# A change to a kernel

A Trainium2 kernel in Tile for eight cores. Each change is traced through the code before it is run; then its result is given, and at the end why.

## The inputs

From the reference program:

~~~python
D_MODEL = 1024
BATCH = 1
SEQ = 512
DEPTH = 2
GRID_W = 64
CTX_LEN = 256
EPS = 1e-6
RNN_WIDTH = D_MODEL
RNN_BLOCKS = 16
RNN_BLOCK = RNN_WIDTH // RNN_BLOCKS
CONV_W = 4
CONV_PAD_L = 2
LRU_C = 8.0
SGU_WIDTH = D_MODEL
SGU_CHUNK = 128
SGU_GROUPS = 8
SGU_GROUP_CH = SGU_WIDTH // SGU_GROUPS
N_HEADS = 16
N_KV_HEADS = 4
Q_PER_KV = N_HEADS // N_KV_HEADS
HEAD_DIM = 64
D_ATTN = N_HEADS * HEAD_DIM
WINDOW = 128
ATT_BLOCK = 128
BAND = ATT_BLOCK + 2 * WINDOW
ATT_SCALE = HEAD_DIM ** -0.5
ROPE_BASE = 10000.0
ROPE_FREQS = HEAD_DIM // 4
N_BRANCH = 3
D_FF = 4 * D_MODEL
OFF_A = 0
OFF_B = OFF_A + RNN_WIDTH
OFF_Q = OFF_B + 2 * SGU_WIDTH
OFF_K = OFF_Q + D_ATTN
OFF_V = OFF_K + N_KV_HEADS * HEAD_DIM
OFF_G = OFF_V + N_KV_HEADS * HEAD_DIM
IN_WIDTH = OFF_G + N_BRANCH * D_MODEL
kernel_name = 'hybrid_prefix_diffusion_block'
_first_inputs = setup_float32
_narrow_inputs = setup_float32
~~~

The reference program's inputs, by name, type and shape, before any split over the cores:

~~~text
x: bfloat16 [1, 512, 1024]
c: bfloat16 [1, 1024]
ctx: bfloat16 [1, 256, 1024]
c_ctx: bfloat16 [1024]
w_mod: bfloat16 [2, 1024, 6144]
b_mod: bfloat16 [2, 6144]
g_norm1: bfloat16 [2, 1024]
w_in: bfloat16 [2, 1024, 7680]
conv_w: bfloat16 [2, 4, 1024]
conv_b: bfloat16 [2, 1024]
lru_wa: bfloat16 [2, 2, 16, 64, 64]
lru_ba: bfloat16 [2, 2, 1024]
lru_wx: bfloat16 [2, 2, 16, 64, 64]
lru_bx: bfloat16 [2, 2, 1024]
lru_lambda: bfloat16 [2, 2, 1024]
sgu_ln_g: bfloat16 [2, 1024]
sgu_ln_b: bfloat16 [2, 1024]
sgu_w: bfloat16 [2, 8, 128, 128]
sgu_b: bfloat16 [2, 8, 128]
q_norm_g: bfloat16 [2, 64]
k_norm_g: bfloat16 [2, 64]
sink: bfloat16 [2, 16]
w_branch: bfloat16 [2, 3, 1024, 1024]
w_out: bfloat16 [2, 1024, 1024]
g_norm2: bfloat16 [2, 1024]
w_ff1: bfloat16 [2, 1024, 4096]
w_ff2: bfloat16 [2, 4096, 1024]
~~~

## The kernel

This version passes the check below. Parts that the changes do not touch are left out, as marked.

~~~python
import math
import numpy as np
import ml_dtypes
import concourse.bass as bass
import concourse.tile as tile
from concourse import mybir
BF = mybir.dt.bfloat16
F32 = mybir.dt.float32
I32 = mybir.dt.int32
ACT = mybir.ActivationFunctionType
ALU = mybir.AluOpType
AX = mybir.AxisListType
CORES = ("core_a", "core_b", "hbm")
GROUPS = [list(range(8))]
D = 1024
EPS = 1e-6
NEG = -1e30
GSET, NSET, ESET = "gelu_apprx_tanh_and_others", "natural_log_exp_and_others", "exp_and_others"
# ... lines 19 to 54 left out
def _consts():
    ident = np.eye(128, dtype=np.float32)
# ... lines 57 to 63 left out
    tok, q = pp // 4, pp % 4
# ... lines 65 to 76 left out
        self.name, self.n, self.nt = name, n, n // 128
class Tok:
    def __init__(self, name, seq, off, xi):
        self.name, self.seq, self.off, self.xi = name, seq, off, xi
        self.sl = slice(off, off + 256)
def kernel(tc, ins, outs):
    nc = tc.nc
    out = outs[0]
    V, S, P, T = nc.vector, nc.scalar, nc.gpsimd, nc.tensor
    SY = nc.sync
    X = Seq("x", 512)
    C = Seq("c", 256)
    X0, X1, TC = Tok("x0", X, 0, 0), Tok("x1", X, 256, 0), Tok("c", C, 0, 1)
    pid = nc.sync.partition_id()
    ET = mybir.EngineType
    MAN = {ET.PE, ET.Activation, ET.DVE}
# ... lines 93 to 95 left out
    def phase(name):
        p = S.preload_act_table_set(name)
        for i in ph["ins"] + ([ph["pre"]] if ph["pre"] is not None else []):
            tc.add_manual_dep(p.ins, i.name, order_only, reason="act table")
        ph["pre"], ph["ins"] = p.ins, []
    def actf(o, i, f, **k):
        r = S.activation(o, i, f, **k)
        if f in TABLED:
            tc.add_manual_dep(r.ins, ph["pre"].name, order_only, reason="act table")
            ph["ins"].append(r.ins)
        return r
    def bcast(o, i, sname, **k):
        with tc.collective(replica_groups=GROUPS, shared_outs=[o], sems=1, stream=sname) as cc:
            (r,) = cc.sems
            inc = cc.remote_dma_broadcast_einops(o, i, remote_sem=r, **k)
            cc.wait_inc(r, inc, acquire=[o])
    def rscatter(o, i, sname, pat):
        with tc.collective(replica_groups=GROUPS, shared_outs=[o], shared_ins=[i], sems=1, stream=sname) as cc:
            (r,) = cc.sems
            inc = cc.remote_dma_broadcast_einops(o, i, remote_sem=r, reduce=pat, op=ALU.add)
            cc.wait_inc(r, inc, acquire=[o], acquire_for_writing=[i])
# ... lines 117 to 124 left out
    ):
        def mmt():
            return mmp.tile([128, 512], F32, name="mm")
        def trt():
            return mmt()[:].bitcast(BF)
        cc2 = cst.tile([128, 2], BF, name="cc2")
        SY.dma_start(out=cc2[:, 0:1], in_=ins["c"][0].rearrange("(p o) -> p o", o=1))
        SY.dma_start(out=cc2[:, 1:2], in_=ins["c_ctx"][:].rearrange("(p o) -> p o", o=1))
        sync_dep = mybir.DependencyInfo(mybir.DependencyClass.Sync, mybir.DependencyReason.DATA)
        paced = []
        def bulk(dst, src, after=None):
            d = SY.dma_start(out=dst, in_=src)
            if len(paced) > 2:
                tc.add_manual_dep(d.ins, paced[-3].name, sync_dep, reason="pace")
            if after is not None:
                tc.add_manual_dep(d.ins, after.name, sync_dep, reason="pace")
            paced.append(d.ins)
            return d
        wmA = act.tile([128, 2 * D], BF, name="P4", bufs=3)
        bulk(wmA[:], ins["w_mod"][0, :, 0:2 * D])
        xin = {}
        for tk in (TC, X0, X1):
# ... lines 147 to 151 left out
        SY.dma_start(out=ctab[:], in_=nc.inline_tensor(_consts(), name="ctabd")[:])
        ident, mleft, mright, ones = ctab[:, 0:128], ctab[:, 128:256], ctab[:, 256:384], ctab[:, 384:512]
# ... lines 154 to 158 left out
        sel16 = cst.tile([16, 512], BF, name="sel16")
# ... lines 160 to 163 left out
        SY.dma_start(out=prow[18:22, :], in_=ins["lru_lambda"][:].rearrange("l k c -> (l k) c"))
        SY.dma_start(out=prow[0:8, :], in_=ins["conv_w"][:].rearrange("l k c -> (l k) c"))
        SY.dma_start(out=prow[8:10, :], in_=ins["conv_b"][:])
        SY.dma_start(out=prow[10:14, :], in_=ins["lru_ba"][:].rearrange("l k c -> (l k) c"))
        SY.dma_start(out=prow[14:18, :], in_=ins["lru_bx"][:].rearrange("l k c -> (l k) c"))
        SY.dma_start(out=prow[22:24, :], in_=ins["sgu_ln_g"][:])
        rows = cst.tile([128, 128], BF, name="rows")
        SY.dma_start(out=rows[0:96, :], in_=ins["b_mod"][:].rearrange("l (k c) -> (l k) c", c=128))
        SY.dma_start(out=rows[96:112, :], in_=ins["g_norm1"][:].rearrange("l (k c) -> (l k) c", k=8))
        SY.dma_start(out=rows[112:128, :], in_=ins["g_norm2"][:].rearrange("l (k c) -> (l k) c", k=8))
# ... lines 174 to 187 left out
        def load_win(l):
            w = ins["w_in"]
            wtok = wts.tile([128, 8, 384], BF, name="wtok")
            wch = wts.tile([128, 5, 8, 128], BF, name="wch")
# ... lines 192 to 198 left out
            ld(wtok[:, :, 0:128], pid * 128 + 3072, 128)
            ld(wtok[:, :, 256:384], pid * 128 + 2048, 128)
            if l == 0:
                load_consts3()
            ld(wch[:, 1], pid * 128 + 1024, 128)
            for b in range(3):
                ld(wch[:, 2 + b], pid * 128 + 4608 + 1024 * b, 128)
            return wtok, wch
        def load_rest(l):
            wb = wts.tile([128, 3, 8, 128], BF, name="wb")
            for b in range(3):
                bulk(wb[:, b], ins["w_branch"][l, b].rearrange("(k p) c -> p k c", p=128))
            wo = wts.tile([128, D], BF, name="wo")
            bulk(wo[:], ins["w_out"][l])
            f1 = wts.tile([128, 8, 512], BF, name="f1")
            bulk(f1[:], ins["w_ff1"][l].rearrange("(k p) c -> p k c", p=128))
            f2 = wts.tile([128, 4, D], BF, name="f2")
            bulk(f2[:], ins["w_ff2"][l].rearrange("(k p) c -> p k c", p=128))
            return wb, wo, f1, f2
        W = {}
        W["wtok"], W["wch"] = load_win(0)
        epst = cst.tile([128, 1], F32, name="epst")
        V.memset(epst[:], EPS)
        tiny = cst.tile([128, 1], F32, name="tiny")
        V.memset(tiny[:], 1e-18)
        lnh = cst.tile([128, 1], F32, name="lnh")
        V.memset(lnh[:], math.log(0.5))
        mods = [{}, {}]
        colt = cst.tile([128, 128], F32, name="colt")
        bcol, gcol = colt[:, 0:96], colt[:, 96:128]
        def mod_part(l, w0, nw, wsrc):
            ps = mmt()
            for i in range(nw):
                t, off = wsrc(w0 + i)
                for k in range(8):
                    T.matmul(ps[:, (i * 8 + k) * 4:(i * 8 + k) * 4 + 4], t[:, off * D + k * 128:off * D + (k + 1) * 128], c4[:], start=True, stop=True)
            pm = modp.tile([128, 16 * nw], F32, name=f"pm{nw}")
            V.tensor_reduce(pm[:].rearrange("p (a i) -> p a i", i=2), ps[:, 0:nw * 32].rearrange("p (a j i) -> p a i j", j=2, i=2), AX.X, ALU.add)
            mg = modp.tile([128, 8, 16 * nw], F32, name=f"mg{nw}")
            bcast(mg[:], pm[:], "m", repeat="R p f -> S p R f")
            def finish():
                ms = modp.tile([128, nw * 8, 2], F32, name=f"ms{nw}")
                V.tensor_reduce(ms[:].rearrange("p a i -> p (a i)"), mg[:].rearrange("p r f -> p f r"), AX.X, ALU.add)
                c0 = l * 48 + w0 * 8
                V.tensor_tensor(ms[:], ms[:], bcol[:, c0:c0 + nw * 8].unsqueeze(2).to_broadcast([128, nw * 8, 2]), ALU.add)
                for i in range(nw):
                    w = w0 + i
                    mv = ms[:, i * 8:i * 8 + 8, :]
                    if w in (1, 4):
                        o2 = l * 8 + (0 if w == 1 else 16)
                        V.scalar_tensor_tensor(mv, mv, 1.0, gcol[:, o2:o2 + 8].unsqueeze(2).to_broadcast([128, 8, 2]), ALU.add, ALU.mult)
                    if w in (2, 5):
                        mb = modp.tile([128, 16], BF, name="mb", bufs=2)
                        V.tensor_copy(mb[:], mv.rearrange("p k i -> p (k i)"))
                        pt = trt()
                        T.transpose(pt[0:16, 0:128], mb[:], ident)
                        mr = modp.tile([16, 128], BF, name="mr", bufs=2)
                        V.tensor_copy(mr[:], pt[0:16, 0:128])
                        pg = mmt()
                        for j in range(4):
                            T.matmul(pg[:, j * 128:(j + 1) * 128], sel16[:, j * 128:(j + 1) * 128], mr[:], start=True, stop=True)
                        mt = modp.tile([128, 2, 256], F32, name=f"mod{w}")
                        S.copy(mt[:].rearrange("p i n -> p (i n)"), pg[:])
                        mods[l][w] = mt
                    else:
                        mods[l][w] = mv
            return finish
        def sumsq(tk, src):
            jk = wk.tile([128, 256], F32, name="jk")
            ss = wk.tile([128, 1], F32, name="ss", bufs=3)
            actf(jk[:], src[:], ACT.Square, accum_out=ss[:])
            return ss
        def rstd2(ss):
            ps = mmt()
            T.matmul(ps[:, 0:1], msum, ss[:], start=True, stop=True)
            rst = wk.tile([128, 1], F32, name="rst", bufs=3)
            actf(rst[:], ps[:, 0:1], ACT.Ln, bias=epst[:], scale=1.0 / D)
            actf(rst[:], rst[:], ACT.Exp, scale=-0.5)
            dgr = wk.tile([128, 128], F32, name="dgr", bufs=3)
            V.tensor_scalar(dgr[:], sel4, rst[:], None, ALU.mult)
            return dgr
        def rstd_of(tk):
            return rstd2(sumsq(tk, xr[tk]))
        xr = {}
        hTs = {}
        def norm_ag(tk, A, B, dgr=None):
            if dgr is None:
                dgr = rstd_of(tk)
            pt = mmt()
            for hf in range(2):
                T.matmul(pt[:, hf * 128:(hf + 1) * 128], xr[tk][:, hf * 128:(hf + 1) * 128], dgr[:], start=True, stop=True)
            pv = pt[:, 0:256].rearrange("p (h q t) -> p q h t", h=2, q=4)
            tm = wk.tile([128, 8, 32], F32, name="tm")
            hs = act.tile([128, 8, 32], BF, name=f"hs{tk.name}")
            bc = lambda a: a[:, :, tk.xi:tk.xi + 1].to_broadcast([128, 8, 32])
            V.tensor_tensor(tm[:].rearrange("p (q h) t -> p q h t", h=2), pv, bc(A).rearrange("p (q h) t -> p q h t", h=2), ALU.mult)
            V.tensor_tensor(hs[:], tm[:], bc(B), ALU.add)
            sq = tk.seq
            if tk.off == 0:
                hTs[sq] = act.tile([128, 8, sq.n], BF, name=f"hT{sq.name}")
            hT = hTs[sq]
            bcast(hT[:, :, tk.sl].rearrange("p k (r t) -> p k r t", r=8), hs[:], tk.name, repeat="R p k t -> S p k R t")
        phase(GSET)
# ... lines 302 to 304 left out
        with tc.manual_schedule(engines=MAN):
# ... lines 306 to 314 left out
            for tk in (TC, X0, X1):
                sss[tk] = sumsq(tk, xin[tk])
                xr[tk] = act.tile([128, 256], F32, name=f"xr{tk.name}")
# ... lines 318 to 327 left out
            t1 = cst.tile([128, 4], F32, name="t1")
# ... lines 329 to 340 left out
            n1 = cst.tile([128, 4], F32, name="n1")
# ... lines 342 to 346 left out
        def consts_sp():
# ... lines 348 to 363 left out
        def consts_late():
# ... lines 365 to 371 left out
            pt = trt()
# ... lines 373 to 382 left out
        def rope_tab(l, E):
# ... lines 384 to 400 left out
        def new_r(s, full):
            r = {"full": full}
            r["qk"] = act.tile([128, s.nt, 3, 64], F32, name=f"qk{s.name}")
            r["v"] = act.tile([128, s.nt, 64], BF, name=f"v{s.name}")
            if full:
                r["vg"] = act.tile([128, s.nt, 128], F32, name=f"vg{s.name}")
                r["mv"] = act.tile([128, s.nt, 2], F32, name=f"mv{s.name}")
                r["G"] = act.tile([128, 3, s.n], BF, name=f"G{s.name}")
                r["ug"] = act.tile([128, s.n], BF, name=f"ug{s.name}")
            return r
        def sect(s, i):
            ps = mmt()
            hT = hTs[s]
            for h in range(s.n // 256):
                for k in range(8):
                    T.matmul(ps[:, h * 256:(h + 1) * 256], W["wch"][:, i, k, :], hT[:, k, h * 256:(h + 1) * 256], start=k == 0, stop=k == 7)
            return ps[:, 0:s.n]
        def tok(s, r, t):
            ps = mmt()
            lo, hi = (0, 384) if r["full"] else (128, 256)
# ... lines 421 to 425 left out
            if r["full"]:
                actf(r["vg"][:, t], ps[:, 256:384], ACT.Gelu_apprx_tanh)
                st = wk.tile([128, 6], F32, name="st")
                V.bn_stats(st[:], r["vg"][:, t])
                V.bn_aggr(r["mv"][:, t], st[:])
        def rnn_a(s):
            ps = sect(s, 0)
            V.tensor_copy(xap[s][:, 2:2 + s.n], ps)
        def rnn_conv(l, s, r):
# ... lines 435 to 444 left out
        def rnn_gate(l, s, r, d):
            n, i = s.n, l * 2 + d
            pa = mmt()
            T.matmul(pa[:, 0:n], bd[:, l * 4 + d * 2, :], r["xc"][:], start=True, stop=True)
            px = mmt()
            T.matmul(px[:, 0:n], bd[:, l * 4 + d * 2 + 1, :], r["xc"][:], start=True, stop=True)
            actf(r["Ta"][:, d], pa[:, 0:n], ACT.Tanh, bias=hb[:, i:i + 1], scale=0.5)
            actf(r["Tx"][:, d], px[:, 0:n], ACT.Tanh, bias=hb[:, 4 + i:5 + i], scale=0.5)
            actf(r["th"][:, d], r["Ta"][:, d], ACT.Tanh, bias=n1[:, i:i + 1], scale=n1[:, i:i + 1])
        def rnn_p(s, r):
            for d in range(2):
                V.scalar_tensor_tensor(r["Tx"][:, d], r["Tx"][:, d], 1.0, r["xc"][:], ALU.add, ALU.mult)
        def rnn_exp(l, s, r):
            for d in range(2):
                i = l * 2 + d
                actf(r["Ta"][:, d], r["Ta"][:, d], ACT.Exp, bias=c1[:, i:i + 1], scale=c1[:, i:i + 1])
                P.tensor_tensor(r["a2"][:, d], r["Ta"][:, d], r["Ta"][:, d], ALU.mult)
        def rnn_mid(l, s, r):
            th = r["th"]
            for d in range(2):
                V.scalar_tensor_tensor(th[:, d], r["a2"][:, d], 1.0, th[:, d], ALU.add, ALU.mult)
                actf(th[:, d], th[:, d], ACT.Ln, bias=tiny[:])
                actf(th[:, d], th[:, d], ACT.Exp, bias=lnh[:], scale=0.5)
        def rnn_scan(l, s, r, h0, need_y=True):
# ... lines 469 to 476 left out
            if need_y:
                r["ya"] = act.tile([128, n], BF, name=f"ya{s.name}")
                V.tensor_tensor(r["ya"][:], r["h"][:, 0], r["h"][:, 1], ALU.add)
            if s is C:
                st = act.tile([128, 2], F32, name="hst")
# ... lines 482 to 484 left out
        def sgu_stats(s, r):
            ma = act.tile([128, 8, s.nt * 2], F32, name=f"ma{s.name}")
            bcast(ma[:], r["mv"][:].rearrange("p t c -> p (t c)"), f"s{s.name}", repeat="R p f -> S p R f")
            r["ma"] = ma
        def sgu_rstd(s, r):
            nt = s.nt
            ma = r["ma"]
            sm = wk.tile([128, nt, 2], F32, name=f"sm{s.name}")
            V.tensor_reduce(sm[:], ma[:].rearrange("p r (t c) -> p t c r", c=2), AX.X, ALU.add)
            mq = wk.tile([128, nt, 8], F32, name=f"mq{s.name}")
            mvw = ma[:].rearrange("p r (t c) -> p t c r", c=2)[:, :, 0, :]
            V.tensor_tensor(mq[:], mvw, mvw, ALU.mult)
            s2 = wk.tile([128, nt], F32, name=f"s2{s.name}")
            V.tensor_reduce(s2[:], mq[:], AX.X, ALU.add)
            mu = wk.tile([128, nt], F32, name=f"mu{s.name}")
            V.tensor_scalar(mu[:], sm[:, :, 0], 0.125, None, ALU.mult)
            V.tensor_tensor(s2[:], s2[:], sm[:, :, 1], ALU.add)
            m2 = wk.tile([128, nt], F32, name=f"m2{s.name}")
            V.tensor_tensor(m2[:], mu[:], mu[:], ALU.mult)
            V.scalar_tensor_tensor(s2[:], s2[:], 0.125, m2[:], ALU.mult, ALU.subtract)
            actf(s2[:], s2[:], ACT.Ln, bias=epst[:])
            actf(s2[:], s2[:], ACT.Exp, scale=-0.5)
            r["mu"], r["rs"] = mu, s2
        def sgu(l, s, r):
            nt = s.nt
            vn = wk.tile([128, nt, 128], BF, name=f"vn{s.name}", bufs=1)
            ps = mmt()
            for t in range(nt):
                V.tensor_scalar(vn[:, t], r["vg"][:, t], r["mu"][:, t:t + 1], r["rs"][:, t:t + 1], ALU.subtract, ALU.mult)
                T.matmul(ps[:, t * 128:(t + 1) * 128], vn[:, t], swt[:, l, :], start=True, stop=True)
            mx = wk.tile([128, nt, 128], BF, name=f"mx{s.name}", bufs=1)
            V.scalar_tensor_tensor(mx[:], ps[:, 0:s.n].rearrange("p (t c) -> p t c", t=nt), prm[:, 22 + l:23 + l],
                                   sgc[:, l, :].unsqueeze(1).to_broadcast([128, nt, 128]), ALU.mult, ALU.add)
            yb = act.tile([128, s.n], BF, name=f"yb{s.name}")
            V.tensor_tensor(yb[:], mx[:].rearrange("p t c -> p (t c)"), r["ug"][:], ALU.mult)
            return yb
        def qk_sq(l, s, r, t0, t1):
            lo = 0 if r["full"] else 2
            nt = t1 - t0
            qk = r["qk"]
            sq = wk.tile([128, 2, 3, 64], F32, name="sq", bufs=2)
            P.tensor_tensor(sq[:, :, lo:3, :], qk[:, t0:t1, lo:3, :], qk[:, t0:t1, lo:3, :], ALU.mult)
            if s is X:
                sw = wk.tile([128, 384], F32, name="sw", bufs=2)
                fv = lambda a: a.rearrange("p (g h f) -> p g h f", h=2, f=16)
                qf = qk[:, t0:t1].rearrange("p t a d -> p (t a d)")
# ... lines 531 to 559 stand in the diff
            if t0 == 0:
                r["kT"] = act.tile([128, s.n], BF, name=f"kT{s.name}")
                r["qT"] = act.tile([128, s.n], BF, name=f"qT{s.name}")
            pt = trt()
            for i in range(nt):
                T.transpose(pt[:, i * 128:(i + 1) * 128], qb[:, i, 128:256], ident)
                if r["full"]:
                    T.transpose(pt[:, 256 + i * 128:384 + i * 128], qb[:, i, 0:128], ident)
            cs = slice(t0 * 128, t1 * 128)
            V.tensor_copy(r["kT"][:, cs], pt[:, 0:nt * 128])
            if r["full"]:
                S.copy(r["qT"][:, cs], pt[:, 256:256 + nt * 128])
        class Unit:
            def __init__(u, l, s, r, rcx, b, h, yc):
                u.l, u.s, u.r, u.rcx, u.b, u.h, u.yc = l, s, r, rcx, b, h, yc
                u.tiles = [t for t in (b - 1, b, b + 1) if 0 <= t < 4] if s is X else []
                u.w = 256 + 128 * len(u.tiles)
            def logits(u):
                hp = slice(u.h * 64, u.h * 64 + 64)
                u.lg = lg = lgp.tile([128, 1024], F32, name="lg")
                b, w = u.b, u.w
                q = u.r["qT"][hp, b * 128:(b + 1) * 128]
                T.matmul(lg[:, 0:256], q, u.rcx["kT"][hp, 0:256], start=True, stop=True)
                for i, t in enumerate(u.tiles):
                    cs = slice(256 + i * 128, 384 + i * 128)
                    T.matmul(lg[:, cs], q, u.r["kT"][hp, t * 128:(t + 1) * 128], start=True, stop=t == b)
                    if t != b:
                        T.matmul(lg[:, cs], ident, mleft if t < b else mright, start=False, stop=True)
                so = 512 + u.l * 2 + u.h
                T.matmul(lg[:, w:w + 1], ones[0:1, :], brow[:, so:so + 1], start=True, stop=True)
                nm = wk.tile([128, 1], F32, name="nm", bufs=4)
                V.tensor_reduce(nm[:], lg[:, 0:w + 1], AX.X, ALU.max, negate=True)
                u.pb = wk.tile([128, 641], BF, name="pb", bufs=2)
                u.den = wk.tile([128, 1], F32, name="den", bufs=4)
                actf(u.pb[:, 0:w + 1], lg[:, 0:w + 1], ACT.Exp, bias=nm[:], accum_out=u.den[:])
            def trans(u):
                pt = trt()
# ... lines 597 to 615 left out
            def fin(u, blk):
                pt = trt()
                T.transpose(pt[:, 0:128], blk["yt"][:], ident)
                V.tensor_copy(u.yc[:, u.b * 128:(u.b + 1) * 128], pt[:, 0:128])
        class Att:
            def __init__(a, l, s, r, rcx):
                a.yc = act.tile([128, s.n], BF, name=f"yc{s.name}")
                a.us = [Unit(l, s, r, rcx, b, h, a.yc) for b in range(s.nt) for h in range(2)]
                a.blks = [{} for _ in range(s.nt)]
                a.s, a.yg = s, None
            def L(a, *ii):
                for i in ii:
                    a.us[i].logits()
            def R(a, *ii):
                for i in ii:
                    a.us[i].trans()
            def D(a, *ii):
                for i in ii:
                    u = a.us[i]
                    u.pv(a.blks[u.b])
                    if u.h:
                        u.fin(a.blks[u.b])
            def gather(a, hf):
                if a.yg is None:
                    a.yg = act.tile([128, 8, a.s.n], BF, name=f"Bc{a.s.name}")
                cs = slice(hf * 256, hf * 256 + 256)
                bcast(a.yg[:, :, cs], a.yc[:, cs], f"y{a.s.name}", repeat="R p t -> S p R t")
        def gather_y(s, y, nm):
            ya = act.tile([128, 8, s.n], BF, name=f"B{nm}{s.name}")
            bcast(ya[:], y[:], f"y{s.name}", repeat="R p t -> S p R t")
            return ya
        def gates(s, r, b):
            ps = sect(s, 2 + b)
            actf(r["G"][:, b], ps, ACT.Tanh, scale=0.5)
        def merge_ab(s, r, yga, ygb):
            acc, t0 = r["Ta"][:, 0], r["Ta"][:, 1]
            for b, (yg, dst) in enumerate(((yga, acc), (ygb, t0))):
                ps = mmt()
                for k in range(8):
                    T.matmul(ps[:, 0:s.n], W["wb"][:, b, k, :], yg[:, k, :], start=k == 0, stop=k == 7)
# ... lines 656 to 668 stand in the diff
            tb = wk.tile([128, 256], F32, name="tb", bufs=2)
            V.scalar_tensor_tensor(tb[:], r["G"][:, 2, tk.sl], 1.0, ps[:, 0:256], ALU.add, ALU.mult)
# ... lines 671 to 676 stand in the diff
                    ps = mmt()
                    T.matmul(ps[:], m[:, j].rearrange("c s p -> c (s p)"), W["wo"][:, hf * 512:(hf + 1) * 512], start=True, stop=True)
                    if hf:
# ... lines 680 to 872 stand in the diff
~~~

## The check

Each version is built for the chip and then run in the instruction-level simulator with its race detector on. The run must end, and the outputs must be finite and agree with the reference within bounds. A version can fail by a data race, a semaphore race, a deadlock, NaN or inf, wrong values, a read of memory that it has not written, or a refusal by the build. The simulator fills memory that was never written with NaN and refuses most reads of bytes that still belong to an earlier tile. Tile gives a tile its slot at its first write; tiles of one tag take their slots in the order in which the code first writes them, while other ready work may be reordered; a deadlock over slots is found when the kernel is built.

## Change 1, to the kernel above

~~~diff
--- before.py
+++ after.py
@@ -531,29 +531,39 @@
                 P.tensor_tensor(fv(sw[:]), fv(qf)[:, :, ::-1, :], fv(rs[l][:, t0:t1].rearrange("p t a d -> p (t a d)")), ALU.mult)
                 r["sw", t0] = sw
             r["sq", t0] = sq
-        def qk_ss(s, r, t0, t1):
+        def qk_ss(s, r, t0, t1, ss, off):
             lo = 0 if r["full"] else 2
             m = 3 - lo
-            if t0 == 0:
-                r["ss"] = wk.tile([128, s.nt, m], F32, name=f"qs{s.name}{m}", bufs=1)
-            V.tensor_reduce(r["ss"][:, t0:t1], r["sq", t0][:, :, lo:3, :], AX.X, ALU.add)
-        def qk_ln(r):
-            ss = r["ss"]
-            actf(ss[:], ss[:], ACT.Ln, bias=epst[:], scale=1.0 / 64)
-            actf(ss[:], ss[:], ACT.Exp, scale=-0.5)
+            r["ss", t0] = ss[:, off:off + (t1 - t0) * m].rearrange("p (t a) -> p t a", a=m)
+            V.tensor_reduce(r["ss", t0], r["sq", t0][:, :, lo:3, :], AX.X, ALU.add)
+        def qk_newton(ss):
+            x, n = ss[:], ss.shape[1]
+            y = wk.tile([128, n], F32, name="nwy", bufs=1)
+            t = wk.tile([128, n], F32, name="nwt", bufs=1)
+            V.tensor_scalar(x, x, 1.0 / 64, EPS, ALU.mult, ALU.add)
+            V.tensor_scalar(y[:].bitcast(I32), x.bitcast(I32), 1, None, ALU.logical_shift_right)
+            V.tensor_scalar(y[:].bitcast(I32), y[:].bitcast(I32), -1.0, 1597463007.0, ALU.mult, ALU.add)
+            for i in range(3):
+                V.tensor_tensor(t[:], y[:], y[:], ALU.mult)
+                V.scalar_tensor_tensor(t[:], t[:], -0.5, x, ALU.mult, ALU.mult)
+                V.scalar_tensor_tensor(y[:] if i < 2 else x, t[:], 1.5, y[:], ALU.add, ALU.mult)
         def qk_rope(l, s, r, t0, t1):
             lo = 0 if r["full"] else 2
             m, nt, qk = 3 - lo, t1 - t0, r["qk"]
             qs = qk[:, t0:t1, lo:3, :]
-            qb = wk.tile([128, nt, 256], BF, name="qb", bufs=2)
             if s is X:
                 V.tensor_tensor(qs, qs, rc[l][:, t0:t1], ALU.mult)
                 V.tensor_tensor(qs, qs, r["sw", t0][:].rearrange("p (t a d) -> p t a d", t=2, a=3), ALU.add)
             else:
                 V.tensor_tensor(qs, qs, qkgf[:, l, lo:3, :].unsqueeze(1).to_broadcast([128, nt, m, 64]), ALU.mult)
+        def qk_fin(l, s, r, t0, t1):
+            lo = 0 if r["full"] else 2
+            m, nt, qk = 3 - lo, t1 - t0, r["qk"]
+            qs = qk[:, t0:t1, lo:3, :]
+            qb = wk.tile([128, nt, 256], BF, name="qb", bufs=2)
             V.tensor_tensor(qb[:, :, lo * 64:192].rearrange("p t (a d) -> p t a d", d=64), qs,
-                            r["ss"][:, t0:t1].unsqueeze(3).to_broadcast([128, nt, m, 64]), ALU.mult)
-            V.tensor_copy(qb[:, :, 192:256], qb[:, :, 128:192])
+                            r["ss", t0].unsqueeze(3).to_broadcast([128, nt, m, 64]), ALU.mult)
+            P.tensor_copy(qb[:, :, 192:256], qb[:, :, 128:192])
             r["qb", t0] = qb
         def qk_tr(l, s, r, t0, t1):
             nt, qb = t1 - t0, r["qb", t0]
@@ -656,13 +666,15 @@
                 V.scalar_tensor_tensor(dst, r["G"][:, b], 1.0, ps[:, 0:s.n], ALU.add, ALU.mult)
             P.tensor_tensor(acc, acc, t0, ALU.add)
             return acc
-        def reduce_add(tk, part, G):
-            dl = act.tile([128, 256], BF, name=f"dl{tk.name}")
-            rscatter(dl[:], part[:].rearrange("p t (q n) -> p (t q) n", q=4), tk.name, "R (S p) u n -> S (p u) n")
+        dls = {}
+        def scatter(tk, part):
+            dls[tk] = act.tile([128, 256], BF, name=f"dl{tk.name}")
+            rscatter(dls[tk][:], part[:].rearrange("p t (q n) -> p (t q) n", q=4), tk.name, "R (S p) u n -> S (p u) n")
+        def radd(tk, G):
             tmp = wk.tile([128, 256], F32, name="jk")
-            V.tensor_tensor(tmp[:], dl[:], G[:, tk.xi], ALU.mult)
+            V.tensor_tensor(tmp[:], dls[tk][:], G[:, tk.xi], ALU.mult)
             V.tensor_tensor(xr[tk][:], xr[tk][:], tmp[:], ALU.add)
-        def merge(l, tk, r, acc, ygc):
+        def merge_c(tk, r, acc, ygc):
             ps = mmt()
             for k in range(8):
                 T.matmul(ps[:, 0:256], W["wb"][:, 2, k, :], ygc[:, k, tk.sl], start=k == 0, stop=k == 7)
@@ -671,6 +683,8 @@
             m = act.tile([128, 2, 8, 16], BF, name="m", bufs=2)
             vw = lambda a: a.rearrange("c (s p j) -> c s j p", s=8, p=16)
             V.tensor_tensor(m[:].rearrange("c j s p -> c s j p"), vw(acc[:, tk.sl]), vw(tb[:]), ALU.add)
+            return m
+        def merge_o(tk, m):
             part = act.tile([128, 2, D], BF, name="P4", bufs=3)
             for j in range(2):
                 for hf in range(2):
@@ -680,193 +694,266 @@
                         S.mul(part[:, j, hf * 512:(hf + 1) * 512], ps[:], 0.5)
                     else:
                         V.tensor_scalar(part[:, j, hf * 512:(hf + 1) * 512], ps[:], 0.5, None, ALU.mult)
-            reduce_add(tk, part, mods[l][2])
-        def ffn(l, tk):
+            scatter(tk, part)
+        def norm_steps(tk, l, w, tail=False):
+            st = {}
+            def n1():
+                st["ss"] = sumsq(tk, xr[tk])
+            def n2():
+                st["d"] = rstd2(st["ss"])
+            def n3():
+                norm_ag(tk, mods[l][w + 1], mods[l][w], st["d"])
+            return [n1, n2, n3]
+        def ffn_steps(tk):
             hT = hTs[tk.seq]
-            ff = act.tile([128, 4, 2, 8, 16], BF, name="ff", bufs=2)
-            for i in range(4):
+            st = {}
+            steps = []
+            def f1(i):
+                if i == 0:
+                    st["ff"] = act.tile([128, 4, 2, 8, 16], BF, name="ff", bufs=2)
                 ps = mmt()
                 for k in range(8):
                     T.matmul(ps[:, 0:256], W["f1"][:, k, i * 128:(i + 1) * 128], hT[:, k, tk.sl], start=k == 0, stop=k == 7)
                 rl = wk.tile([128, 256], BF, name="rl")
                 S.activation(rl[:], ps[:, 0:256], ACT.Relu)
                 vw = rl[:].rearrange("c (s p j) -> c s j p", s=8, p=16)
-                V.tensor_tensor(ff[:, i].rearrange("c j s p -> c s j p"), vw, vw, ALU.mult)
-            part = act.tile([128, 2, D], BF, name="P4", bufs=3)
+                V.tensor_tensor(st["ff"][:, i].rearrange("c j s p -> c s j p"), vw, vw, ALU.mult)
+            def f2(j, hf):
+                if j == 0 and hf == 0:
+                    st["part"] = act.tile([128, 2, D], BF, name="P4", bufs=3)
+                part = st["part"]
+                ps = mmt()
+                for k in range(4):
+                    T.matmul(ps[:], st["ff"][:, k, j].rearrange("c s p -> c (s p)"), W["f2"][:, k, hf * 512:(hf + 1) * 512], start=k == 0, stop=k == 3)
+                if hf:
+                    S.copy(part[:, j, hf * 512:(hf + 1) * 512], ps[:])
+                else:
+                    V.tensor_copy(part[:, j, hf * 512:(hf + 1) * 512], ps[:])
+                if j == 1 and hf == 1:
+                    scatter(tk, part)
+            for i in range(4):
+                steps.append(lambda i=i: f1(i))
             for j in range(2):
                 for hf in range(2):
-                    ps = mmt()
-                    for k in range(4):
-                        T.matmul(ps[:], ff[:, k, j].rearrange("c s p -> c (s p)"), W["f2"][:, k, hf * 512:(hf + 1) * 512], start=k == 0, stop=k == 3)
-                    if hf:
-                        S.copy(part[:, j, hf * 512:(hf + 1) * 512], ps[:])
-                    else:
-                        V.tensor_copy(part[:, j, hf * 512:(hf + 1) * 512], ps[:])
-            reduce_add(tk, part, mods[l][5])
-        for l in range(2):
-            last = l == 1
-            toks = (X0, X1) if last else (X0, X1, TC)
-            if last:
-                for tk in (X0, X1, TC):
-                    norm_ag(tk, mods[l][1], mods[l][0])
+                    steps.append(lambda j=j, hf=hf: f2(j, hf))
+            return steps
+        def run(*steps):
+            for x in steps:
+                x()
+        def usect(s, r):
+            ps = sect(s, 1)
+            actf(r["ug"][:], ps, ACT.Gelu_apprx_tanh)
+        def nset_rnn_attn(l, rx, rk, last, extra=None):
+            phase(NSET)
+            rnn_exp(l, C, rk)
+            rnn_exp(l, X, rx)
+            ax = Att(l, X, rx, rk)
+            ax.L(0)
+            ax.L(1)
+            rnn_mid(l, C, rk)
+            ax.R(0)
+            rnn_mid(l, X, rx)
+            ax.R(1)
+            h0 = rnn_scan(l, C, rk, (0.0, 0.0), need_y=not last)
+            ax.L(2)
+            ax.D(0)
+            rnn_scan(l, X, rx, h0)
+            yax = gather_y(X, rx["ya"], "a")
+            ax.L(3)
+            ax.D(1)
+            sgu_rstd(X, rx)
+            ax.R(2)
+            if extra:
+                extra()
+            ax.R(3)
+            ybx = gather_y(X, sgu(l, X, rx), "b")
+            ax.D(2, 3)
+            ax.gather(0)
+            ax.L(4)
+            ax.L(5)
+            ax.R(4)
+            acx = merge_ab(X, rx, yax, ybx)
+            ax.R(5)
+            ax.L(6)
+            ax.D(4, 5)
+            ax.L(7)
+            m0 = merge_c(X0, rx, acx, ax.yg)
+            ax.R(6)
+            merge_o(X0, m0)
+            ax.R(7)
+            ax.D(6, 7)
+            ax.gather(1)
+            return ax, acx
+        rx, rk = new_r(X, True), new_r(C, True)
+        phase(GSET)
+        l = 0
+        with tc.manual_schedule(engines=MAN):
+            rnn_a(C)
+            rnn_a(X)
+            rnn_conv(l, C, rk)
+            consts_sp()
+            rnn_conv(l, X, rx)
+            rnn_gate(l, C, rk, 0)
+            rnn_gate(l, C, rk, 1)
+            rnn_gate(l, X, rx, 0)
+            rnn_gate(l, X, rx, 1)
+            tok(C, rk, 0)
+            tok(C, rk, 1)
+            sgu_stats(C, rk)
+            qk_sq(l, C, rk, 0, 2)
+            consts_late()
+            tok(X, rx, 0)
+            rope_tab(0, V)
+            wmB = wts.tile([128, 4 * D], BF, name="f1")
+            bulk(wmB[:], ins["w_mod"][0, :, 2 * D:6 * D])
+            wmA1 = act.tile([128, 2 * D], BF, name="P4", bufs=3)
+            bulk(wmA1[:], ins["w_mod"][1, :, 0:2 * D])
+            wmB1 = wts.tile([128, 4 * D], BF, name="f2")
+            bulk(wmB1[:], ins["w_mod"][1, :, 2 * D:6 * D])
+            tok(X, rx, 1)
+            qk_sq(l, X, rx, 0, 2)
+            tok(X, rx, 2)
+            tok(X, rx, 3)
+            ssq = wk.tile([128, 18], F32, name="ssq0", bufs=1)
+            qk_ss(C, rk, 0, 2, ssq, 12)
+            qk_ss(X, rx, 0, 2, ssq, 0)
+            qk_sq(l, X, rx, 2, 4)
+            sgu_stats(X, rx)
+            rnn_p(C, rk)
+            rnn_p(X, rx)
+            usect(C, rk)
+            qk_rope(l, C, rk, 0, 2)
+            qk_rope(l, X, rx, 0, 2)
+            usect(X, rx)
+            gates(X, rx, 0)
+            qk_ss(X, rx, 2, 4, ssq, 6)
+            qk_newton(ssq)
+            gates(X, rx, 1)
+            qk_fin(l, C, rk, 0, 2)
+            qk_fin(l, X, rx, 0, 2)
+            qk_tr(l, C, rk, 0, 2)
+            qk_tr(l, X, rx, 0, 2)
+            gates(X, rx, 2)
+            qk_rope(l, X, rx, 2, 4)
+            qk_fin(l, X, rx, 2, 4)
+            qk_tr(l, X, rx, 2, 4)
+            fin0b = mod_part(0, 2, 4, lambda w: (wmB, w - 2))
+            fin1 = mod_part(1, 0, 6, lambda w: (wmA1, w) if w < 2 else (wmB1, w - 2))
+            W["wb"], W["wo"], W["f1"], W["f2"] = load_rest(0)
+            ax, acx = nset_rnn_attn(l, rx, rk, False, lambda: sgu_rstd(C, rk))
+            yac = gather_y(C, rk["ya"], "a")
+            ybc = gather_y(C, sgu(l, C, rk), "b")
+            phase(ESET)
+            ac = Att(l, C, rk, rk)
+            ac.L(0, 1)
+            gates(C, rk, 0)
+            ac.R(0)
+            fin0b()
+            m1 = merge_c(X1, rx, acx, ax.yg)
+            merge_o(X1, m1)
+            ac.L(2)
+            ac.R(1)
+            ac.L(3)
+            ac.D(0, 1)
+            gates(C, rk, 1)
+            ac.R(2)
+            ac.R(3)
+            gates(C, rk, 2)
+            ac.D(2, 3)
+            ac.gather(0)
+            phase(NSET)
+            radd(X0, mods[0][2])
+            a1, a2, a3 = norm_steps(X0, 0, 3)
+            a1()
+            a2()
+            acc = merge_ab(C, rk, yac, ybc)
+            a3()
+            radd(X1, mods[0][2])
+            b1, b2, b3 = norm_steps(X1, 0, 3)
+            b1()
+            b2()
+            mc = merge_c(TC, rk, acc, ac.yg)
+            b3()
+            merge_o(TC, mc)
+            W["wtok"], W["wch"] = load_win(1)
+            f = ffn_steps(X0)
+            run(*f[0:4])
+            fin1()
+            rope_tab(1, V)
+            run(*f[4:8])
+            radd(TC, mods[0][2])
+            c1_, c2_, c3_ = norm_steps(TC, 0, 3)
+            c1_()
+            f = ffn_steps(X1)
+            run(f[0], c2_, f[1], c3_, *f[2:8])
+            radd(X0, mods[0][5])
+            a1, a2, a3 = norm_steps(X0, 1, 0)
+            a1()
+            f = ffn_steps(TC)
+            run(f[0], a2, f[1], a3, *f[2:8])
+            radd(X1, mods[0][5])
+            b1, b2, b3 = norm_steps(X1, 1, 0)
+            run(b1, b2, b3)
+            W["wb"], W["wo"], W["f1"], W["f2"] = load_rest(1)
+            l = 1
+            rx, rk = new_r(X, True), new_r(C, False)
+            radd(TC, mods[0][5])
+            c1_, c2_, c3_ = norm_steps(TC, 1, 0)
+            run(c1_, c2_, c3_)
             phase(GSET)
-            rx, rk = new_r(X, True), new_r(C, not last)
-            def usect(s, r):
-                ps = sect(s, 1)
-                actf(r["ug"][:], ps, ACT.Gelu_apprx_tanh)
-            with tc.manual_schedule(engines=MAN):
-                if not last:
-                    rnn_a(C)
-                    rnn_a(X)
-                    rnn_conv(l, C, rk)
-                    consts_sp()
-                    rnn_conv(l, X, rx)
-                    rnn_gate(l, C, rk, 0)
-                    rnn_gate(l, C, rk, 1)
-                    rnn_gate(l, X, rx, 0)
-                    rnn_gate(l, X, rx, 1)
-                    tok(C, rk, 0)
-                    tok(C, rk, 1)
-                    sgu_stats(C, rk)
-                    consts_late()
-                    rope_tab(0, V)
-                    wmB = wts.tile([128, 4 * D], BF, name="f1")
-                    bulk(wmB[:], ins["w_mod"][0, :, 2 * D:6 * D])
-                    wmA1 = act.tile([128, 2 * D], BF, name="P4", bufs=3)
-                    bulk(wmA1[:], ins["w_mod"][1, :, 0:2 * D])
-                    wmB1 = wts.tile([128, 4 * D], BF, name="f2")
-                    bulk(wmB1[:], ins["w_mod"][1, :, 2 * D:6 * D])
-                    tok(X, rx, 0)
-                    tok(X, rx, 1)
-                    qk_sq(l, C, rk, 0, 2)
-                    qk_sq(l, X, rx, 0, 2)
-                    usect(C, rk)
-                    usect(X, rx)
-                    qk_ss(C, rk, 0, 2)
-                    qk_ss(X, rx, 0, 2)
-                    rnn_p(C, rk)
-                    tok(X, rx, 2)
-                    tok(X, rx, 3)
-                    qk_sq(l, X, rx, 2, 4)
-                    sgu_stats(X, rx)
-                else:
-                    rope_tab(1, V)
-                    rnn_a(X)
-                    tok(X, rx, 0)
-                    rnn_conv(l, X, rx)
-                    tok(X, rx, 1)
-                    qk_sq(l, X, rx, 0, 2)
-                    rnn_gate(l, X, rx, 0)
-                    tok(X, rx, 2)
-                    rnn_gate(l, X, rx, 1)
-                    tok(X, rx, 3)
-                    qk_ss(X, rx, 0, 2)
-                    qk_sq(l, X, rx, 2, 4)
-                    sgu_stats(X, rx)
-                    rnn_a(C)
-                    usect(X, rx)
-                    tok(C, rk, 0)
-                    tok(C, rk, 1)
-                    qk_ss(X, rx, 2, 4)
-                    rnn_conv(l, C, rk)
-                    qk_sq(l, C, rk, 0, 2)
-                    rnn_gate(l, C, rk, 0)
-                    rnn_gate(l, C, rk, 1)
-                    rnn_p(C, rk)
-                phase(NSET)
-                if last:
-                    qk_ss(C, rk, 0, 2)
-                else:
-                    qk_ss(X, rx, 2, 4)
-                qk_ln(rk)
-                qk_ln(rx)
-                rnn_exp(l, C, rk)
-                qk_rope(l, C, rk, 0, 2)
-                qk_rope(l, X, rx, 0, 2)
-                qk_tr(l, C, rk, 0, 2)
-                qk_tr(l, X, rx, 0, 2)
-                rnn_exp(l, X, rx)
-                ax = Att(l, X, rx, rk)
-                ax.L(0, 1)
-                rnn_mid(l, C, rk)
-                h0 = rnn_scan(l, C, rk, (0.0, 0.0), need_y=not last)
-                ax.R(0)
-                rnn_p(X, rx)
-                rnn_mid(l, X, rx)
-                ax.R(1)
-                qk_rope(l, X, rx, 2, 4)
-                ax.D(0)
-                qk_tr(l, X, rx, 2, 4)
-                if not last:
-                    fin0b = mod_part(0, 2, 4, lambda w: (wmB, w - 2))
-                ax.L(2)
-                rnn_scan(l, X, rx, h0)
-                yax = gather_y(X, rx["ya"], "a")
-                ax.D(1)
-                ax.R(2)
-                ax.L(3)
-                sgu_rstd(X, rx)
-                ax.R(3)
-                ax.D(2)
-                if not last:
-                    sgu_rstd(C, rk)
-                    fin1 = mod_part(1, 0, 6, lambda w: (wmA1, w) if w < 2 else (wmB1, w - 2))
-                    W["wb"], W["wo"], W["f1"], W["f2"] = load_rest(0)
-                ybx = gather_y(X, sgu(l, X, rx), "b")
-                ax.D(3)
-                ax.gather(0)
-                phase(ESET)
-                ax.L(4)
-                gates(X, rx, 0)
-                ax.L(5)
-                ax.R(4)
-                gates(X, rx, 1)
-                ax.R(5)
-                ax.D(4)
-                ax.L(6)
-                ax.D(5)
-                ax.L(7)
-                ax.R(6)
-                gates(X, rx, 2)
-                acx = merge_ab(X, rx, yax, ybx)
-                ax.R(7)
-                ax.D(6, 7)
-                ax.gather(1)
-                if not last:
-                    fin0b()
-                merge(l, X0, rx, acx, ax.yg)
-                if not last:
-                    yac = gather_y(C, rk["ya"], "a")
-                    ybc = gather_y(C, sgu(l, C, rk), "b")
-                    ac = Att(l, C, rk, rk)
-                    ac.L(0, 1)
-                    for b in range(3):
-                        gates(C, rk, b)
-                    ac.R(0)
-                    ac.L(2)
-                    ac.R(1)
-                    ac.L(3)
-                merge(l, X1, rx, acx, ax.yg)
-                if not last:
-                    ac.D(0, 1)
-                    ac.R(2, 3)
-                    ac.D(2, 3)
-                    ac.gather(0)
-                    acc = merge_ab(C, rk, yac, ybc)
-                    merge(l, TC, rk, acc, ac.yg)
-            phase(NSET)
-            for tk in toks:
-                norm_ag(tk, mods[l][4], mods[l][3])
-            for tk in toks:
-                ffn(l, tk)
-            if not last:
-                W["wtok"], W["wch"] = load_win(1)
-                W["wb"], W["wo"], W["f1"], W["f2"] = load_rest(1)
-                fin1()
-        for tk, nm in ((X0, "Bax"), (X1, "Bbx")):
-            xo = act.tile([128, 256], BF, name=f"dl{tk.name}")
-            V.tensor_copy(xo[:], xr[tk][:])
-            fin = act.tile([128, 8, 256], BF, name=nm)
-            bcast(fin[:], xo[:], tk.name, repeat="R p n -> S p R n")
-            ov = out[0, tk.sl, :].rearrange("(r p) (q n) -> (p q) r n", r=8, q=4)
-            SY.dma_start(out=ov, in_=fin[:])
+            rnn_a(X)
+            tok(X, rx, 0)
+            rnn_conv(l, X, rx)
+            tok(X, rx, 1)
+            rnn_gate(l, X, rx, 0)
+            qk_sq(l, X, rx, 0, 2)
+            rnn_a(C)
+            rnn_gate(l, X, rx, 1)
+            tok(C, rk, 0)
+            rnn_conv(l, C, rk)
+            tok(C, rk, 1)
+            tok(X, rx, 2)
+            ssq = wk.tile([128, 14], F32, name="ssq1", bufs=1)
+            qk_ss(X, rx, 0, 2, ssq, 0)
+            rnn_gate(l, C, rk, 0)
+            rnn_gate(l, C, rk, 1)
+            qk_sq(l, C, rk, 0, 2)
+            tok(X, rx, 3)
+            qk_ss(C, rk, 0, 2, ssq, 12)
+            qk_sq(l, X, rx, 2, 4)
+            sgu_stats(X, rx)
+            rnn_p(X, rx)
+            usect(X, rx)
+            qk_rope(l, X, rx, 0, 2)
+            qk_rope(l, C, rk, 0, 2)
+            rnn_p(C, rk)
+            gates(X, rx, 0)
+            qk_ss(X, rx, 2, 4, ssq, 6)
+            qk_newton(ssq)
+            gates(X, rx, 1)
+            qk_fin(l, C, rk, 0, 2)
+            qk_fin(l, X, rx, 0, 2)
+            qk_rope(l, X, rx, 2, 4)
+            qk_fin(l, X, rx, 2, 4)
+            gates(X, rx, 2)
+            qk_tr(l, C, rk, 0, 2)
+            qk_tr(l, X, rx, 0, 2)
+            qk_tr(l, X, rx, 2, 4)
+            ax, acx = nset_rnn_attn(l, rx, rk, True)
+            m1 = merge_c(X1, rx, acx, ax.yg)
+            merge_o(X1, m1)
+            radd(X0, mods[1][2])
+            run(*norm_steps(X0, 1, 3))
+            radd(X1, mods[1][2])
+            f = ffn_steps(X0)
+            run(*norm_steps(X1, 1, 3))
+            run(*f)
+            run(*ffn_steps(X1))
+            for tk, nm in ((X0, "Bax"), (X1, "Bbx")):
+                radd(tk, mods[1][5])
+                xo = act.tile([128, 256], BF, name=f"dl{tk.name}")
+                V.tensor_copy(xo[:], xr[tk][:])
+                fin = act.tile([128, 8, 256], BF, name=nm)
+                bcast(fin[:], xo[:], tk.name, repeat="R p n -> S p R n")
+                ov = out[0, tk.sl, :].rearrange("(r p) (q n) -> (p q) r n", r=8, q=4)
+                SY.dma_start(out=ov, in_=fin[:])
~~~

### Trace

1. Diff contents, in order.
 - `qk_ss` now writes slices of a shared `ssq` tile. `qk_newton` replaces `qk_ln` and adds tags `nwy` and `nwt`.
 - `qk_rope` loses its last part to `qk_fin`, tag `qb` with bufs=2. The copy of columns 192:256 moves from V to P.
 - `reduce_add` splits into `scatter` and `radd`, joined by `dls[tk]`, tag `dl…`.
 - `merge` splits into `merge_c` (tag `m`, bufs=2) and `merge_o` (tag `P4`).
 - `norm_steps` and `ffn_steps` return closures using `ff`, `P4`, `hT…`.
 - `nset_rnn_attn` reorders attention, scan, SGU and merge.
 - Everything from layer 0's `rnn_a(C)` to the output moves under one `manual_schedule`. `fin1()` moves from after all layer-0 FFN work to the middle of it.

2. Does `ssq` have unwritten columns when `qk_newton` reads it? Layer 0 has width 18: X 0:2 writes 0:6, X 2:4 writes 6:12 and C writes 12:18, since m=3 and there are two tiles. Layer 1 has width 14: X writes 0:6 and 6:12, and C with m=1 writes 12:14. All of these precede `qk_newton(ssq)` on V. Every column is covered.

3. Newton arithmetic. x becomes mean + EPS, positive. The shift on an int32 view is exact in raw-bit mode. The next line runs in fp32: `-1.0 * i + 1597463007.0`. Values near 5e8 to 1.6e9 exceed 2^24, so the result rounds by up to about 64 units, a relative seed error near 1e-5. The seed is only a few percent accurate anyway, and three iterations bring it to fp32 noise. Each iteration forms y·y, then ×-0.5×x, then (+1.5)×y, which is correct. The third writes x, so `ssq` holds the reciprocal root.

4. `P.tensor_copy(qb[:, :, 192:256], qb[:, :, 128:192])`: both operands are in SBUF, which GpSimd may access. Each core copies within its own partitions. Tile orders it behind the V write and ahead of the transposes.

5. Tag `qb`, bufs=2. Layer 0: fin C, fin X0, tr C, tr X0, then fin X2. The third write follows the first reader. Layer 1: fin C, fin X0, fin X2, and only then `gates(X, rx, 2)` and tr C. Here V stops at the third `qb` until PE has transposed C's. Does PE need V for that? PE has gates 2, whose PSUM is emptied by ACT, then C's transposes, fed by the finished C `qb`. The mm tiles just before are gates 0 and 1, also emptied by ACT. V stalls and resumes, with no cycle.

6. Tags `sq` and `sw`, bufs=2. Layer 0 writes sq for C, X0 and then X2, with both `qk_ss` calls ahead of the third. Layer 1 has X0 reduced before C's is written, and C's before or beside X2's, with X0's slot already free. `sw` has two tiles per layer. These hold.

7. Attention tags. `pb` with bufs=2: L0, L1, R0, R1, L2, L3, R2, R3, L4, L5, R4, R5, L6, L7. Never are more than two awaiting R. `den` with bufs=4: for C, L0 to L3 precede D0, which makes four live. For X, L4, L5 and L6 precede D4, which makes three. The body of `trans` is left out, but at most two units stand between R and D, as before.

8. `dls[tk]`. X0: scatter in `merge_o`, radd with mods[0][2], scatter in FFN, radd with mods[0][5], and likewise in layer 1. X1 and TC alternate the same way. The dict entry is always read before it is replaced, and `xo`, reusing `dl…`, follows its `radd`.

9. `hTs`. `ffn_steps` binds `hTs[tk.seq]` when it is called. `ffn_steps(X0)` follows a3 and b3. `ffn_steps(TC)` is created after c3_ has run inside X1's list. The layer-1 hTx is first written by a3 after f[0] of TC, when X1's f[0:4] have been emitted. No list binds a stale tile.

10. `mods`. `fin0b()` yields w=2..5 of layer 0 before any `radd`. `fin1()` yields layer 1 w=0..5 before `norm_steps(X0, 1, 0)` runs. The Python keys are present. What about storage? For w in (2, 5), `finish` does `mt = modp.tile([128, 2, 256], F32, name=f"mod{w}")`. The tag holds no l, so mods[0][2] and mods[1][2] share `mod2`, and mods[0][5] and mods[1][5] share `mod5`. The other vectors are views of `ms2`, `ms4` and `ms6`, which differ by nw and do not meet.

11. Who still reads the layer-0 tiles after `fin1()`? The new order is: `run(*f[0:4])`, `fin1()`, `rope_tab(1, V)`, `run(*f[4:8])`, `radd(TC, mods[0][2])`, FFN X1, `radd(X0, mods[0][5])`, FFN TC, `radd(X1, mods[0][5])`, `radd(TC, mods[0][5])`. So one reader of layer 0's `mod2` and three of its `mod5` come after the second tile's first write. Before the change, `fin1()` stood after `for tk in toks: ffn(l, tk)`, so every reader had been emitted first.

12. Slot count of those tags. The line that opens `modp` is left out. `mb` and `mr` in that pool carry an explicit bufs=2, while `mod{w}` carries none and takes the pool's default. A default of 1 is what those overrides suggest. With 2 slots the overlap would be harmless, and that cannot be read from the print.

13. One slot, followed by hand. ACT is in MAN and so keeps its order. Inside `fin1()`, the `S.copy(mt…)` for w=2 needs `mod2`, released only by `radd(TC, mods[0][2])` on V. V must first issue fin1's own copies, including w=5's `mb` and `mr` copies, then rope_tab and the V halves of f2. Whether V gets there depends on free PSUM slots. Grant that it does. The `S.copy` for w=5 then needs `mod5`, released after `radd(X0, mods[0][5])`. That add reads `dls[X0]`, filled by `scatter(X0)` from `part`, whose hf=1 halves are `S.copy(part…)` on ACT, queued behind the w=5 copy. The copy therefore waits for the add, the add for the scatter, the scatter for a later ACT copy, and that copy for the first. The cycle closes irrespective of timing.

14. Could it become stale data instead? Tile gives the second tile a slot only after all accessors of the first, the later adds included. So it is no race or wrong read, but a slot deadlock found at build.

15. Remaining places. Wts tags: `load_win(1)` follows the last `gates(C, rk, 2)`, and `load_rest(1)` follows all FFN steps of TC and `merge_c(TC…)`. `P4` with bufs=3: wmA1 is read by `mod_part(1…)` before the parts. Activation tables: gates of C use Tanh under ESET, whose set has tanh; Ln and Exp run under NSET. Layer-1 `rk` lacks "G", and nothing requests it.

16. Weighing. The arithmetic, `ssq` coverage, `qb`, `dls` and `hTs` all hold. The one fault found is `fin1()` moved ahead of the readers of layer 0's `mod2` and `mod5`. It is certain with one slot per tag, and the missing pool line is the only doubt. The forecast is a deadlock over `mod5`, or `mod2` sooner, reported while the kernel is built.

Verdict before the run: it deadlocks (chance of passing: 17 in 100).

### Result

The version deadlocked.

~~~text
concourse.bass_interp.DeadlockException: Deadlock detected!
Tile f1_1872 (needed by I-1873, InstDMACopy from kernel.py::136) is waiting for a slot of tag 'f1' (without tag= or offset=, a tile's tag is its name) of pool 'wts' (bufs=1); all of that tag's slots are held by f1_823.
Tile f2_1874 (needed by I-1875, InstDMACopy from kernel.py::136) is waiting for a slot of tag 'f2' (without tag= or offset=, a tile's tag is its name) of pool 'wts' (bufs=1); all of that tag's slots are held by f2_825.
Tile mod5_1594 (needed by I-1595, InstTensorCopy from kernel.py::261) is waiting for a slot of tag 'mod5' (without tag= or offset=, a tile's tag is its name) of pool 'modp' (bufs=1); all of that tag's slots are held by mod5_1289.
If the tiles on a line above must be live at the same time, raise bufs= for their tag or give some of them another tag.
Core 0, ins I-1616, InstTensorCopy from kernel.py::729 deadlocked waiting for instruction I-1595, InstTensorCopy from kernel.py::261 to start in instruction I-1616
Core 0, ins I-1628, InstTensorCopy from kernel.py::729 deadlocked waiting for instruction I-1616, InstTensorCopy from kernel.py::729 to start in instruction I-1628
Core 0, ins I-1630, InstRemoteDMABroadcastHostgenTriggerAnt from kernel.py::113 deadlocked waiting for instruction I-1616, InstTensorCopy from kernel.py::729 to complete in instruction I-1630
Core 0, ins I-1630, InstRemoteDMABroadcastHostgenTriggerAnt from kernel.py::113 deadlocked waiting for instruction I-1628, InstTensorCopy from kernel.py::729 to complete in instruction I-1630
Core 0, ins I-1632, InstRemoteDMABroadcastHostgenTriggerAnt from kernel.py::115 deadlocked waiting for instruction I-1630, InstRemoteDMABroadcastHostgenTriggerAnt from kernel.py::113 to complete in instruction I-1632
Core 0, ins I-1632, InstRemoteDMABroadcastHostgenTriggerAnt from kernel.py::115 deadlocked waiting for instruction I-1616, InstTensorCopy from kernel.py::729 to complete in instruction I-1632
[cut]
~~~

## Trying a fix

Step 13 found this cycle: mod5_1594, taken by I-1595 at line 261, waits for mod5_1289, and I-1616 at line 729 stands behind it. Step 11 lists `mod2` too. Layer 1's `mod2` and `mod5` writes must follow layer 0's last readers; waiting costs no storage.

~~~diff
--- before.py
+++ after.py
@@ -225,4 +225,5 @@
         V.memset(lnh[:], math.log(0.5))
         mods = [{}, {}]
+        mod_late = []
         colt = cst.tile([128, 128], F32, name="colt")
         bcol, gcol = colt[:, 0:96], colt[:, 96:128]
@@ -255,10 +256,15 @@
                         mr = modp.tile([16, 128], BF, name="mr", bufs=2)
                         V.tensor_copy(mr[:], pt[0:16, 0:128])
-                        pg = mmt()
-                        for j in range(4):
-                            T.matmul(pg[:, j * 128:(j + 1) * 128], sel16[:, j * 128:(j + 1) * 128], mr[:], start=True, stop=True)
-                        mt = modp.tile([128, 2, 256], F32, name=f"mod{w}")
-                        S.copy(mt[:].rearrange("p i n -> p (i n)"), pg[:])
-                        mods[l][w] = mt
+                        def spread(w=w, mr=mr):
+                            pg = mmt()
+                            for j in range(4):
+                                T.matmul(pg[:, j * 128:(j + 1) * 128], sel16[:, j * 128:(j + 1) * 128], mr[:], start=True, stop=True)
+                            mt = modp.tile([128, 2, 256], F32, name=f"mod{w}")
+                            S.copy(mt[:].rearrange("p i n -> p (i n)"), pg[:])
+                            mods[l][w] = mt
+                        if l == 1:
+                            mod_late.append(spread)
+                        else:
+                            spread()
                     else:
                         mods[l][w] = mv
@@ -901,4 +907,5 @@
             c1_, c2_, c3_ = norm_steps(TC, 1, 0)
             run(c1_, c2_, c3_)
+            run(*mod_late)
             phase(GSET)
             rnn_a(X)
~~~

Both layer-1 copies now follow `radd(TC, mods[0][5])`, the last layer-0 reader, and precede `radd(X0, mods[1][2])`. No slot is added. The two `mr` tiles stay live longer, which exactly fills bufs=2, and no later `mr` is written. The waits for `f1` and `f2` should clear once the FFN steps run. The main doubt is a second fault in the reordered layer 1 that this deadlock hid. Chance of passing: 68 in 100.

The patched version passed the check.

The pass confirms that the layer-1 gate copies of fin1() closed the cycle; it was not run on a chip. The patch cures the fault and gives up making both gate tiles amid layer 0's FFN work. Delaying `mod2` too was not shown to be needed: no `mod2` waiter is listed, and no run tested it alone. "Taken by I-1595" should read "needed by": `mod5_1594` never got the slot.

## Why change 1 failed

The rule comes from the message and the code: `mod5` has one slot, freed only after the old tile's last reader, and an engine in `MAN` keeps code order. The name `f"mod{w}"` carries no layer, so both layers share that slot. The passing kernel reused the tag safely, because its `fin1()` stood after `ffn(l, tk)` for every `tk`.

On a chip. The build stops while the instructions are being ordered, so no program exists and nothing reaches a chip.

The trace in hindsight. Steps 10, 11 and 13 decided it. The part of the ACT cycle from I-1595 to the scatter is in the message, and the link back through the add comes from the code.

Step 12 inferred one slot from a left-out line. The message settles it with bufs=1.

Step 13 is false in "released after `radd(X0, mods[0][5])`". Three adds read the tile, as step 11 counts, and the last is `radd(TC, mods[0][5])`. The cycle closes at the first of them all the same.

Step 13's "Grant that it does" left open whether V gets past `mod2`, and step 16 offered "`mod2` sooner". The message lists no `mod2` waiter, and ACT had reached I-1595, which stands behind the w=2 copy, so `mod2` had been freed.

The waits of `f1_1872` and `f2_1874` came from `load_rest(1)`, behind FFN work that never ran. They needed no repair of their own, since the patched version passed without one.

Step 7 on `trans` rested on lines not printed. Step 15 on table contents is borne out by the Trainium skill's page "ScalarE: Activation LUTs", which lists tanh in `exp_and_others` and both exp and ln in `natural_log_exp_and_others`. Its "Ln and Exp run under NSET" is not the whole of it: the Exp in C's layer-0 `logits` runs after `phase(ESET)`, whose set has exp too.

To carry over. When a block that writes per-layer tiles is moved earlier under a manual engine order, list the old tile's remaining readers for each tag that both layers share and that has too few slots for both tiles. Then check whether any of them is queued behind the new tile's first write on the same engine, or depends, directly or through other engines, on an instruction that is.
